# A change to a kernel

A Trainium2 kernel in raw Bass. Each change is traced through the code before it is run; then its result is given, and at the end why.

## The inputs

From the reference program:

~~~python
D_MODEL = 1024
BATCH = 1
SEQ = 512
DEPTH = 2
PLE_DIM = 256
N_EVEN = (DEPTH + 1) // 2
N_ODD = DEPTH // 2
A_WIDTH = D_MODEL // 2
A_GROUPS = 4
A_GROUP_DIM = A_WIDTH // A_GROUPS
A_CHUNK = 128
B_HEADS = 4
B_HEAD_DIM = (D_MODEL // 2) // B_HEADS
B_WIDTH = B_HEADS * B_HEAD_DIM
B_CONV = 4
B_CHUNK = 64
C_HEADS = 8
C_HEAD_DIM = D_MODEL // (2 * C_HEADS)
C_VALUE_DIM = 2 * C_HEAD_DIM
Q_BLOCK = 128
D_FF = 4 * D_MODEL
EVEN_IN = 2 * A_WIDTH + 4 * B_WIDTH + 2 * B_HEADS
NORM_EPS = 1e-6
RES_SCALE = 0.5
N_MIXERS = 2
N_GLA = (DEPTH + 1) // 2
N_NSA = DEPTH // 2
ROPE_THETA = 10000.0
NEG = -1e30
BIG = 1e9
GLA_HEADS = 4
GLA_DK = D_MODEL // 2 // GLA_HEADS
GLA_DV = D_MODEL // GLA_HEADS
GLA_QK = GLA_HEADS * GLA_DK
GLA_V = GLA_HEADS * GLA_DV
GLA_GATE_RANK = 16
GLA_GATE_NORMALIZER = 16.0
GLA_CHUNK = 64
GLA_IN = 2 * GLA_QK + GLA_V + GLA_GATE_RANK + GLA_V
NSA_HEADS = 16
NSA_GROUPS = 4
NSA_HPG = NSA_HEADS // NSA_GROUPS
NSA_DH = D_MODEL // NSA_HEADS
CMP_BLOCK = 32
def setup_inputs(seed=0):
    out = dict(first_inputs(seed))
    for name, value in second_inputs(seed + 1).items():
        if name != "x":
            out[name + "_2"] = value
    return out
def setup_inputs(seed=0):
    import zlib
    import numpy as np
    out = dict(_drawn_inputs(seed))
    spreads = {}
    factors = {'ln_ple': 3.231,
     'gla_b_gk_2': 8.0,
     'nsa_b_gate_2': 8.0,
     'nsa_pe_k_2': 52.506,
     'nsa_pe_v_2': 6.289}
    for name, (base, spread) in spreads.items():
        noise = np.random.default_rng([zlib.crc32(name.encode()), seed]).standard_normal(out[name].shape)
        drawn = base * np.exp(spread * noise) if base else spread * noise
        out[name] = __import__('jax').numpy.asarray(drawn.astype(out[name].dtype))
    for name, factor in factors.items():
        out[name] = (out[name] * factor).astype(out[name].dtype)
    return out
~~~

## The kernel

This version passes the check below. Parts that the changes do not touch are left out, as marked.

~~~python
import math
from contextlib import ExitStack
import numpy as np
import concourse.bass as bass
from concourse import mybir
F32 = mybir.dt.float32
I32 = mybir.dt.int32
U32 = mybir.dt.uint32
FR = mybir.dt.float32r
BF = mybir.dt.bfloat16
ALU = mybir.AluOpType
ACT = mybir.ActivationFunctionType
AX = mybir.AxisListType
NEG = -1.0e30
EPS = 1e-6
# ... lines 16 to 22 stand in the diff
N_CM, N_CN, N_BD, N_IR, N_INV, N_N2 = 0, 128, 256, 260, 264, 266
def constants():
    p = np.arange(128)
    j, i = p[:, None], p[None, :]
    c = np.zeros((128, C_N), np.float32)
# ... lines 28 to 32 left out
    g = np.zeros((128, G_N), np.float32)
    g[:, G_US:G_US + 128] = j < i
    for k in range(6):
        w = 2 ** k
        m = (j // (2 * w) == i // (2 * w)) & (j // w % 2 == 1) & (i // w % 2 == 0)
# ... lines 38 to 43 stand in the diff
    l = np.zeros((128, L_N), np.float32)
    l[:, L_M:L_M + 128] = (j <= i) & (j // 64 == i // 64)
    l[:, L_R:L_R + 512] = np.arange(512)[None, :] % 64 != 0
    n = np.zeros((128, N_N), np.float32)
    n2 = np.zeros((128, N_N2), np.float32)
    n[:, N_NM:N_NM + 512] = np.where(x <= j, 0, NEG)
    def rot(src):
        m = np.zeros((128, 128), np.float32)
# ... lines 52 to 76 left out
def weight_plan(I):
# ... lines 78 to 80 left out
    def F(w, c0, c1):
        plan.extend(("F", rows(w)[:, 0:8, c:c + 256]) for c in range(c0, c1, 256))
# ... lines 83 to 87 left out
        def up(q):
            F(I["w_mlp1"][i], 1024 * q, 1024 * q + 1024)
# ... lines 90 to 100 left out
    S(w, 3072, 3080)
# ... lines 102 to 109 stand in the diff
    ple(0)
    w = I["w_qkv_o"][0]
    for c in (0, 256):
        F(w, c, c + 256)
        F(w, 1024 + c, 1024 + c + 256)
    T(w, 2048, 3072)
    for c in (512, 768):
        F(w, c, c + 256)
        F(w, 1024 + c, 1024 + c + 256)
# ... lines 119 to 139 left out
    def wait_ge(self, *a, **k):
        return self
# ... lines 142 to 146 left out
        self.do, self.name, self.seen, self.made, self.table = do, name, {}, 0, "ln_exp"
    def wait_ge(self, sem, n):
        if sem is not None and self.seen.get(sem.name, 0) < n:
            self.seen[sem.name] = n
            self.do.wait_ge(sem, n)
# ... lines 152 to 162 left out
    def up(self, name, *event, by=1):
        self.n[name] = self.n.get(name, 0) + by
        if event:
            self.put(event, name, self.n[name])
        return self.sem(name), by
# ... lines 168 to 170 left out
    def at(self, *event):
        if not self.known:
            return None, 0
        name, n = self.value[event]
        return self.sem(name), n
# ... lines 176 to 179 left out
class Banks:
# ... lines 181 to 185 left out
    def take(self, *job, keep=False, bank=None):
# ... lines 187 to 197 left out
    def drop(self, *job):
        self.kept.discard(self.where[job][0])
    def empty(self, *job):
        b, n = self.where[job]
        return self.book.sem(f"bank{b}_read"), n - 1
    def filled(self, *job):
        return self.book.sem(f"bank{self.where[job][0]}_full"), 1
    def full(self, *job):
        b, n = self.where.get(job, (0, 1))
        return self.book.sem(f"bank{b}_full"), n
    def read(self, *job):
        return self.book.sem(f"bank{self.where[job][0]}_read"), 1
    def free(self, *job):
        b, n = self.where.get(job, (0, 1))
        return self.book.sem(f"bank{b}_read"), n
EVEN, MLP0, PLE0, ODD, MLP1, PLE1, GLA, NSA = range(8)
# ... lines 214 to 269 left out
    before = None
# ... lines 271 to 274 left out
        before = kind, pair
# ... lines 276 to 280 left out
def bass_decoder_pair(nc, I, K, out):
    with ExitStack() as ctx:
# ... lines 283 to 285 left out
        ps = Banks(book)
        up, at, now = book.up, book.at, book.now
        H = sb("H", [128, 4, 1024])
        XH = sb("XH", [128, 8, 512], FR)
        XL = sb("XL", [128, 8, 512], FR)
        NR, NS_ = 2, 3
        RAW = sb("RAW", [128, NR, 2048])
        WH = sb("WH", [128, NS_, 1024], FR)
        WL = sb("WL", [128, NS_, 1024], FR)
        with nc.sbuf_tensor("HP", [128, 2, 2, 8, 512], FR) as HP:
            pass
        with nc.sbuf_tensor("PP0", [128, 20480], F32):
            with nc.sbuf_tensor("PP", [128, 2, 2, 512], FR) as PP:
                pass
        AR = sb("AR", [128, 12, 2048])
        CS = sb("CS", [128, 1152])
        XN = sb("XN", [128, 2, 1024])
        TM = sb("TM", [128, 4, 512])
        CB = sb("CB", [128, C_N])
        COL = sb("COL", [128, 158])
        ST = sb("ST", [128, 304])
        PSUM = ctx.enter_context(nc.psum_tensor("PSUM", [128, 8, 512], F32))
        PS = [PSUM[:, i, :] for i in range(8)]
        IDT = CB[:, C_ID:C_ID + 128]
        ONE = CB[:, C_ONE:C_ONE + 128]
        UTR = CB[:, C_U:C_U + 128]
        EPSC = CB[:, C_EPS:C_EPS + 1]
        LNQC = CB[:, C_LNQ:C_LNQ + 1]
# ... lines 314 to 317 left out
        def slot(i, n=1):
            return AR[:, i:i + n, :].rearrange("p a b -> p (a b)")
# ... lines 320 to 322 left out
        def b1(ap, n):
            return ap.unsqueeze(1).broadcast_to([ap.shape[0], n, ap.shape[1]])
        def b2(ap, n):
            return ap.unsqueeze(2).broadcast_to([ap.shape[0], ap.shape[1], n])
        def quad(ap):
            return ap.rearrange("p (h t) -> p h t", h=4)
        turn = turns()
        tm_at = {name: i for i, (name, _) in enumerate(turn)}
        def tm(*name):
            return TM[:, tm_at[name] % 4, :]
        def tm_clear(*name):
            if tm_at[name] < 4:
                return None, 0
            kind, *job = turn[tm_at[name] - 4][1]
            if kind == "full":
                return ps.full(*job)
            if kind == "free":
                return ps.free(*job)
            return at(kind, *job)
        def bank(*job):
            return PS[ps.where[job][0]]
        def tt(x, o, a, b, op):
            return x.do.tensor_tensor(o, a, b, op)
        def ts(x, o, a, s1, s2, op0, op1=None):
            if op1 is None:
                return x.do.tensor_scalar(o, a, s1, None, op0)
            return x.do.tensor_scalar(o, a, s1, s2, op0, op1)
        def stt(x, o, a, s, b, op0, op1):
            return x.do.scalar_tensor_tensor(out=o, in0=a, scalar=s, in1=b, op0=op0, op1=op1)
        def act(a, o, i, func, **kw):
            if func in (ACT.Ln, ACT.Exp):
                if a.table != "ln_exp":
                    a.do.preload_act_table_set("natural_log_exp_and_others")
                a.table = "ln_exp"
            elif func not in (ACT.Square, ACT.Copy, ACT.Abs, ACT.Relu):
                a.table = func
            return a.do.activation(o, i, func, **kw)
        def step(x, instruction):
            instruction.then_inc(*up(x.name + "_step"))
            x.wait_ge(*now(x.name + "_step"))
# ... lines 363 to 369 left out
        first_part = {}
# ... lines 371 to 374 left out
        def part_views(j):
# ... lines 376 to 386 left out
            hi = WH[:, j % NS_, 0:k * c].rearrange("p (k n) -> p k n", k=k)
# ... lines 388 to 394 left out
        def act_weights(a, upto):
            while a.made <= upto and a.made < len(parts):
                j = a.made
                r, hi, _ = part_views(j)
                a.wait_ge(*at("raw", parts[j][0]))
                if j >= NS_:
                    a.wait_ge(*at("used", j - NS_))
                a.do.copy(hi, r).then_inc(*up("w_hi", "w_hi", j))
                a.made += 1
        def dve_weights(v, upto):
            while v.made <= upto and v.made < len(parts):
                j = v.made
                r, hi, lo = part_views(j)
                v.wait_ge(*at("w_hi", j))
                tt(v, lo, r, hi.bitcast(F32), ALU.subtract).then_inc(*up("w_lo", "w", j))
                u, i, n = parts[j]
                if i == n - 1:
                    book.same(("raw_split", u), ("w", j))
                v.made += 1
        def part(p, kind):
# ... lines 415 to 417 left out
            _, hi, lo = part_views(j)
# ... lines 419 to 430 left out
        def several(p, job, items, bank=None):
# ... lines 432 to 436 left out
        def turned(p, job, items, bank=None):
# ... lines 438 to 444 left out
        def feat_slowly(p, job, n, bank, count, before=0):
# ... lines 446 to 463 left out
        def feat(p, job, n, kind="F", keep=False):
# ... lines 465 to 493 left out
        def toks(p, tag, ready, n_parts=4, kind="T", xs=None, tail=False, head=False, mid=(), after=None,
                 tiles=(0, 1, 2, 3), banks=(None,) * 4, often=False):
# ... lines 496 to 529 left out
        def normed(n):
            def ready(p, j, t):
                p.wait_ge(*at("xl", n, t, 1))
            return ready
# ... lines 534 to 604 left out
        def rest_of_x(x, n, t, h):
            x.wait_ge(*at("x_hi", n, t, h))
            hi = XH[:, 4 * h:4 * h + 4, 128 * t:128 * t + 128]
# ... lines 608 to 641 left out
        def pe_mlp(p, l):
# ... lines 643 to 649 left out
            def down(q, c):
                last = q == 3
                toks(p, ("down", l, q, c), hid_ready(l, q), xs=(HP[:, q % 2, 0], HP[:, q % 2, 1]), tail=last and c == 1,
                     after=(lambda t: pe_ready(p, n + 1, t)) if last and c else None)
# ... lines 654 to 699 left out
        def dve_mlp(v, l):
            n = (MLP0, MLP1)[l]
            def up_(q):
                for m in range(8):
# ... lines 704 to 708 left out
                    hi = HP[:, q % 2, 0, m, :]
# ... lines 710 to 726 left out
            for k in range(2):
                v.wait_ge(*at("p_hi", l, k))
                hi = PP[:, 0, k, :]
# ... lines 730 to 741 left out
        def pe_ple(p, l):
# ... lines 743 to 747 left out
            def after(t):
# ... lines 749 to 808 left out
                    dve_weights(v, j + 6)
# ... lines 810 to 815 stand in the diff
        def nv(i):
            return slot(i).rearrange("p (n h t) -> p n h t", n=4, h=4)
        GR, BR, KB, QN, KN, VT = hv(0), hv(1), hv(2), hv(3), hv(4), hv(5)
        QKV = (QN, KN, VT)
        QKV_LATER = [(j, m) for j in range(3) for m in range(4)][2:]
        EZ = slot(6).rearrange("p (m t) -> p m t", m=4)
        UT = slot(7).rearrange("p (m t) -> p m t", m=4)
# ... lines 823 to 828 left out
        mu, va = slot(9)[:, 1536:1552], slot(9)[:, 1552:1568]
        VB, KD, AT, QK, Y = nv(9), nv(10), nv(11), nv(1), nv(0)
        XY = slot(8).rearrange("p (n s h t) -> p n s h t", n=4, s=2, h=4)
        M = slot(5)[:, 0:1024].rearrange("p (n h t) -> p n h t", n=4, h=4)
# ... lines 833 to 839 stand in the diff
        def heads_of(b, l, r):
# ... lines 841 to 844 left out
        def pe_gate(p, g):
            p.wait_ge(*at("vn"))
            p.wait_ge(*ps.free("ws"))
            several(p, ("gate", g), lambda b: [
                (b[:, 128 * n:128 * n + 128], VG[:, n, 128 * g:128 * g + 128], WT[:, g, :]) for n in range(4)])
        def pe_l2(p, j, ms):
            for m in ms:
                p.wait_ge(*at("sq", j, m))
                several(p, ("l2", j, m), lambda b: [(b[:, :], ONE, tm("sq", j, m))])
# ... lines 854 to 860 left out
        def pe_even(p):
# ... lines 862 to 865 left out
            feats_first(p, [("es",), ("qkv", 0, 0), ("qkv", 0, 1)], EVEN, "SFF",
                        [lambda: pe_turn(p, EVEN, 2), lambda: pe_turn(p, EVEN, 3), rows_turned])
            p.wait_ge(*ps.free("es"))
            turned(p, ("few_t", "e"), lambda b: [
                (b[:, 8 * t:8 * t + 8], tm("few", "e")[0:8, 128 * t:128 * t + 128]) for t in range(4)])
            def decay_sums():
                p.wait_ge(*at("g"))
                several(p, ("gc",), lambda b: [(b[:, 0:16], UTR, gg)])
            def after(t):
                if t == 0:
                    pe_row(p, "g", 2)
                elif t == 1:
# ... lines 878 to 884 stand in the diff
                if i < 3:
                    pe_row(p, "b", 1 + i)
# ... lines 887 to 910 stand in the diff
                for _ in range(n):
                    next(pieces)
            beside(3)
            for n in range(4):
# ... lines 915 to 928 stand in the diff
                    p.wait_ge(*ps.free("m", lv, n))
                    several(p, ("xy", lv, n), lambda b: [
# ... lines 931 to 937 stand in the diff
                several(p, ("m", 6, n), lambda b: [(b[l, 64 * h:64 * h + 64], AT[u, n, h, l], XY[u, n, 0, h, :])
                                                   for h in range(4)])
            for n in range(4):
                p.wait_ge(*ps.free("m", 6, n))
# ... lines 942 to 954 stand in the diff
                        p.wait_ge(*at("w", w))
                        m = chain(p, bank(*job)[:, :], three(lambda k: (XH[:, 2 * i + k, cs], XL[:, 2 * i + k, cs]),
# ... lines 957 to 963 stand in the diff
                            m.then_inc(*up("w_used", "used", w))
                    yield
            products = [x for c in range(2) for x in [gm(c)] * 4]
            def gm_product():
                next(products.pop(0))
            def head_norm(n):
# ... lines 970 to 975 stand in the diff
                    p.wait_ge(*at("kg"))
                    several(p, ("ks", n), lambda b: heads_of(b, lambda h: KB[:, h, n, :], lambda h: SS[:, h, :]))
                    gm_product()
                    p.wait_ge(*ps.free("ks", n))
                p.wait_ge(*at("y_zero"))
                p.wait_ge(*at("y_diagonal", n))
# ... lines 982 to 1006 stand in the diff
            for c in range(2):
                toks(p, ("eo", c), heads_ready, 2, xs=(XH[:, 4:8, :], XL[:, 4:8, :]), tail=True,
                     after=(lambda t: pe_ready(p, MLP0, t)) if c else None)
        def act_row(a, w, n):
            a.wait_ge(*ps.full("row", w, n))
            a.do.copy((GR if w == "g" else BR)[:, :, n, :], quad(bank("row", w, n)[:, :])).then_inc(*ps.read("row", w, n))
        def act_squares(a, j, ms):
            for m in ms:
                a.wait_ge(*at("qkv", j, m))
                a.wait_ge(*tm_clear("sq", j, m))
                act(a, tm("sq", j, m), QKV[j][:, m, :, :].rearrange("p n t -> p (n t)"), ACT.Square).then_inc(
                    *up("sq", "sq", j, m))
        def act_l2(a, j, ms):
            for m in ms:
                x = tm("sq", j, m)
                a.wait_ge(*ps.full("l2", j, m))
                act(a, x, bank("l2", j, m)[:, :], ACT.Ln, bias=EPSC).then_inc(*ps.read("l2", j, m))
                a.wait_ge(*ps.free("l2", j, m))
                bias = {"bias": LNQC} if j == 0 else {}
                act(a, x, x, ACT.Exp, scale=-0.5, **bias).then_inc(*up("l2_scale", "l2_scale", j, m))
        def act_decays(a, n):
            a.wait_ge(*at("decay_diff", n))
            act(a, DT[2 * (n % 2)], DT[2 * (n % 2)], ACT.Exp).then_inc(*up("decay", "decay", n))
        def act_even(a):
            j = first_part["es",]
            act_weights(a, j + 3)
            a.wait_ge(*ps.full("few_t", "e"))
            pv = bank("few_t", "e")[:, 0:32].rearrange("p (n a h) -> p n a h", n=4, a=2)
            act(a, v4(beta), pv[:, :, 0, :], ACT.Sigmoid).then_inc(*up("beta", "beta"))
            a.wait_ge(*ps.free("few_t", "e"))
            step(a, act(a, e1, gy, ACT.Abs))
            step(a, act(a, e1, e1, ACT.Exp, scale=-1.0))
            act(a, e1, e1, ACT.Ln, bias=ONEC).then_inc(*up("soft", "soft"))
            a.wait_ge(*at("a_log"))
            act(a, ST[:, 12:16], ST[:, 12:16], ACT.Exp).then_inc(*up("soft", "a_exp"))
            def conv(j, m):
# ... lines 1043 to 1045 left out
                act(a, y, bank("qkv", j, m)[:, :], ACT.Copy, scale=col(R_CV + 36 + 4 * j + m)).then_inc(
# ... lines 1047 to 1058 left out
            for t in range(4):
# ... lines 1060 to 1063 left out
                elif t == 1:
# ... lines 1065 to 1067 left out
                    act(a, v4(gr), GR[:, :, :, 127].rearrange("p h n -> p n h"), ACT.Exp).then_inc(*up("ec", "gl"))
# ... lines 1069 to 1071 left out
            def z_gate(m):
                a.wait_ge(*ps.full("ez", m))
                act(a, EZ[:, m, :], bank("ez", m)[:, :], ACT.Silu).then_inc(*ps.read("ez", m))
                act_weights(a, first_part["ez", m] + 3)
            def gate(m):
                a.wait_ge(*ps.full("eu", m))
                a.wait_ge(*tm_clear("gu", m))
                act(a, tm("gu", m), bank("eu", m)[:, :], ACT.Gelu_apprx_tanh).then_inc(*ps.read("eu", m))
                act_weights(a, first_part["eu", m] + 3)
            for i, (j, m) in enumerate(QKV_LATER):
# ... lines 1082 to 1159 stand in the diff
                    if c:
# ... lines 1161 to 1164 left out
        def dve_row(v, w, n):
            v.wait_ge(*at("g"))
            v.wait_ge(*at("beta"))
            v.wait_ge(*tm_clear("row", w, n))
            src, base = (gg, UTR) if w == "g" else (beta, IDT)
            tt(v, quad(tm("row", w, n)), b1(base, 4), b2(v4(src)[:, n, :], 128), ALU.mult).then_inc(*up("row", "row", w, n))
        def dve_gate(v, g):
            v.wait_ge(*ps.full("gate", g))
            v.wait_ge(*at("bs"))
            stt(v, quad(UT[:, g, :]), quad(bank("gate", g)[:, :]), col(R_VG + g), b1(BS[:, 128 * g:128 * g + 128], 4),
                ALU.mult, ALU.add).then_inc(*ps.read("gate", g))
        def dve_l2(v, j, ms):
            for m in ms:
                x = QKV[j][:, m, :, :].rearrange("p n t -> p (n t)")
                v.wait_ge(*at("l2_scale", j, m))
                tt(v, x, x, tm("sq", j, m), ALU.mult).then_inc(*up("l2", "l2", j, m))
        def dve_token_form(v, name, n, dst, sc):
            v.wait_ge(*ps.full(name, n))
            v.wait_ge(*ps.free("gate", 3))
            v.wait_ge(*at("ec"))
# ... lines 1185 to 1223 stand in the diff
            pv = bank("few_t", "e")[:, 0:32].rearrange("p (n a h) -> p n a h", n=4, a=2)
            tt(v, v4(gy), pv[:, :, 1, :], b1(ST[:, 8:12], 4), ALU.add).then_inc(*ps.read("few_t", "e"))
# ... lines 1226 to 1228 left out
            stt(v, v4(gg), v4(gy), -1.0, b1(ST[:, 12:16], 4), ALU.mult, ALU.mult).then_inc(*up("g", "g"))
# ... lines 1230 to 1246 left out
            v.do.tensor_copy(gc, bank("gc")[:, 0:16]).then_inc(*ps.read("gc"))
# ... lines 1248 to 1260 left out
            def gate(m):
                v.wait_ge(*ps.free("eu", m))
                v.wait_ge(*ps.free("gate", m))
                tt(v, UT[:, m, :], UT[:, m, :], tm("gu", m), ALU.mult).then_inc(*up("ut", "ut", m))
                dve_weights(v, first_part["eu", m] + 3)
            for i, (j, m) in enumerate(QKV_LATER):
# ... lines 1267 to 1269 left out
                if i == 0:
                    v.wait_ge(*ps.free("ev", 3))
                    step(v, v.do.tensor_reduce(mu, vg, AX.X, ALU.add))
                    ts(v, mu, mu, 1.0 / 128, None, ALU.mult).then_inc(*up("v_mean", "v_mean"))
                elif i == 2:
# ... lines 1275 to 1308 stand in the diff
                    m = tt(v, M[:, n, :, :], bank("m", lv, n)[:, 0:256].rearrange("p (h t) -> p h t", h=4),
                           b1(LM[lv], 4), ALU.mult)
                    m.then_inc(*ps.read("m", lv, n))
                if lv <= 4:
                    dve_token_form(v, "kd", lv - 1, KD, ec)
                for n in range(4):
                    v.wait_ge(*ps.full("xy", lv, n))
                    v.wait_ge(*at("y0", n))
# ... lines 1317 to 1325 stand in the diff
                    tt(v, slot(2), slot(2), slot(0), ALU.mult).then_inc(*up("kg", "kg"))
                if lv == 3:
                    v.wait_ge(*ps.full("qk", 3))
# ... lines 1329 to 1334 stand in the diff
                tt(v, XL[:, g, :], UT[:, g, :], hi.bitcast(F32), ALU.subtract).then_inc(*up("gm_lo", "gm_lo", g))
            def gm_add(c, t):
                o = H[:, t, 512 * c:512 * c + 512]
                v.wait_ge(*ps.full("eg", c, t))
                tt(v, o, o, bank("eg", c, t)[:, :], ALU.add).then_inc(*ps.read("eg", c, t))
# ... lines 1340 to 1378 stand in the diff
                    o = H[:, t, 512 * c:512 * c + 512]
                    v.wait_ge(*ps.full("eo", c, t))
                    v.wait_ge(*ps.free("eg", c, t))
# ... lines 1382 to 1387 left out
        def pool_even(g):
            g.wait_ge(*at("xl", EVEN, 3, 1))
            load(g, "c_gdn", ("c_gdn",), CS[:, 0:G_N], K["c_gdn"])
# ... lines 1391 to 1395 left out
            tt(g, vg, vg, b2(mu, 128), ALU.subtract).then_inc(*up("centred", "centred"))
            g.wait_ge(*at("v_scale"))
# ... lines 1398 to 1406 stand in the diff
        lam, qg, sg = ST[:, 8:12], ST[:, 12:13], ST[:, 13:14]
# ... lines 1408 to 1432 left out
        def pe_odd(p):
# ... lines 1434 to 1486 left out
            toks(p, ("oo", 0), odd_ready, mid=[lambda i=i: round_(i) for i in range(NO, LAST_ROUND + 1)], often=True,
                 banks=(0, 1, 2, 3))
# ... lines 1489 to 1698 left out
        def dve_out_add(v, i, t):
            Y, _ = out_slots(i)
# ... lines 1701 to 2033 left out
        F = slot(9).rearrange("p (l g c) -> p l g c", l=16, g=4)
# ... lines 2035 to 2272 left out
            def z_gate(m):
                z = NZ[:, m, :]
                a.wait_ge(*ps.full("nz", m))
                a.wait_ge(*ps.full("cmp", 1, 1))
                step(a, act(a, z, bank("nz", m)[:, :], ACT.Exp, scale=-1.0))
                step(a, act(a, z, z, ACT.Ln, bias=ONEC))
                act(a, z, z, ACT.Exp, scale=-1.0).then_inc(*up("nz_sig", "nz_sig", m))
                act_weights(a, first_part["nz", m] + 3)
# ... lines 2281 to 2425 left out
            def z_gate(m):
                z = NZ[:, m, :]
                v.wait_ge(*at("nz_sig", m))
                tt(v, z, bank("nz", m)[:, :], z, ALU.mult).then_inc(*ps.read("nz", m))
                dve_weights(v, first_part["nz", m] + 3)
# ... lines 2431 to 2668 left out
    arrays, I, K = {}, {}, {}
# ... lines 2670 to 2672 left out
        I[name] = nc.dram_tensor(f"in_{name}_dram", a.shape, _mybir.dt.from_np(a.dtype), kind="ExternalInput").ap()
# ... lines 2674 to 2680 left out
~~~

## The check

Each version is built for the chip and then run in the instruction-level simulator with its race detector on. The run must end, and the outputs must be finite and agree with the reference within bounds. A version can fail by a data race, a semaphore race, a deadlock, NaN or inf, wrong values, a read of memory that it has not written, or a refusal by the build. The simulator fills memory that was never written with NaN and refuses most reads of bytes that still belong to an earlier tile.

## Change 1, to the kernel above

~~~diff
--- before.py
+++ after.py
@@ -16,7 +16,7 @@
 LAM_INIT = 0.8 - 0.6 * math.exp(-0.3)
 C_ID, C_ONE, C_U, C_EPS, C_LNQ = 0, 128, 256, 384, 385
 C_N = 386
-G_US, G_LM, G_L0T, G_N = 0, 128, 448, 512
+G_US, G_LM, G_L0T, G_ID, G_N = 0, 128, 448, 512, 576
 A_B, A_K, A_N = 0, 512, 640
 L_M, L_R, L_N = 0, 128, 640
 N_NM, N_P, N_DA, N_DB, N_N = 0, 512, 640, 896, 1152
@@ -38,6 +38,7 @@
         at = G_LM + 64 * (k - 1) if k else G_L0T
         for b in (slice(0, 64), slice(64, 128)):
             g[b, at:at + 64] = m[b, b] if k else m.T[b, b]
+            g[b, G_ID:G_ID + 64] = np.eye(64)
     x = np.arange(512)[None, :] - 384
     b = np.where(x <= j, (x - j).astype(np.float32), np.float32(NEG)).astype(np.float32)
     b = np.concatenate([b, (j // 64 == i // 64).astype(np.float32)], 1)
@@ -102,8 +103,8 @@
     F(w, 1024, 1280)
     T(w, 512, 1024)
     F(w, 1280, 2560)
+    F(w, 0, 512)
     F(w, 2560, 3072)
-    F(w, 0, 512)
     T(I["w_out_e"][0], 0, 1024, 0, 4)
     T(I["w_out_e"][0], 0, 1024, 4, 8)
     mlp(0)
@@ -810,6 +811,7 @@
         UST = CS[:, G_US:G_US + 128]
         LM = [None] + [CS[:, G_LM + 64 * k:G_LM + 64 * k + 64] for k in range(5)]
         L0T = CS[:, G_L0T:G_L0T + 64]
+        IDC = CS[:, G_ID:G_ID + 64]
         HALVES = slice(0, 64), slice(64, 128)
         def hv(i):
             return slot(i).rearrange("p (h n t) -> p h n t", h=4, n=4)
@@ -833,7 +835,7 @@
         SS = quad(slot(7)[:, 0:512])
         RR = [quad(slot(5)[:, 1024 * i:1024 * i + 512]) for i in range(2)]
         VN = [quad(slot(5)[:, 1024 * i + 512:1024 * i + 1024]) for i in range(2)]
-        DT = [XN[:, 0, 0:512], XN[:, 0, 512:1024], XN[:, 1, 0:512], XN[:, 1, 512:1024]]
+        DT = [quad(XN[:, n // 2, 512 * (n % 2):512 * (n % 2) + 512]) for n in range(4)]
         beta, gy, e1, gg, gc, ec, gr = (ST[:, 16 + 16 * i:32 + 16 * i] for i in range(7))
         def v4(ap):
             return ap.rearrange("p (n h) -> p n h", n=4)
@@ -878,7 +880,7 @@
                     pe_row(p, "g", 3)
                 elif t == 3:
                     pe_row(p, "b", 0)
-            toks(p, ("ev",), normed(EVEN), after=after,
+            toks(p, ("ev",), normed(EVEN), after=after, banks=(0, 1, 2, 3),
                  mid=[decay_sums, lambda: pe_row(p, "g", 0), lambda: pe_row(p, "g", 1)])
             for i, (j, m) in enumerate(QKV_LATER):
                 feat(p, ("qkv", j, m), EVEN)
@@ -887,24 +889,22 @@
                 if i == 2:
                     p.wait_ge(*at("ws"))
                     turned(p, ("ws",), lambda b: [(b[:, 128 * g:128 * g + 128], WS[:, g, :]) for g in range(4)])
-                if i in (3, 4):
-                    pe_l2(p, 0, (2 * i - 6, 2 * i - 5))
-                elif i == 6:
-                    pe_gate(p, 0)
-                elif i == 7:
-                    for g in range(1, 4):
+                if i in (2, 3):
+                    pe_l2(p, 0, (2 * i - 4, 2 * i - 3))
+                elif i in (7, 8):
+                    pe_l2(p, 1, (2 * i - 14, 2 * i - 13))
+                if i in (8, 9):
+                    for g in (2 * i - 16, 2 * i - 15):
                         pe_gate(p, g)
-                elif i in (8, 9):
-                    pe_l2(p, 1, (2 * i - 16, 2 * i - 15))
-            feat(p, ("ez", 0), EVEN)
+            feat(p, ("eu", 0), EVEN)
             for n in range(4):
                 p.wait_ge(*at("qkv", 2, 3))
                 pe_token_form(p, "vb", n, VT)
-            feat(p, ("ez", 1), EVEN)
+            feat(p, ("eu", 1), EVEN)
             for n in range(4):
                 pe_products(p, n)
             def dense():
-                for job in [("ez", 2), ("ez", 3)] + [("eu", m) for m in range(4)]:
+                for job in [("eu", 2), ("eu", 3)] + [("ez", m) for m in range(4)]:
                     yield from feat_slowly(p, job, EVEN, None, 8)
             pieces = dense()
             def beside(n):
@@ -915,14 +915,14 @@
                 p.wait_ge(*at("y0", n))
                 several(p, ("m0", n), lambda b: [(b[c, 64 * h:64 * h + 64], XY[c, n, 1, h, :], IDT[c, c])
                                                  for h in range(4) for c in HALVES])
-            beside(1)
+            beside(2)
             for lv in range(1, 6):
                 for n in range(4):
                     p.wait_ge(*(ps.free("m0", n) if lv == 1 else ps.free("xy", lv - 1, n)))
                     several(p, ("m", lv, n), lambda b: [(b[c, 64 * h:64 * h + 64], AT[c, n, h, c], XY[c, n, 0, h, :])
                                                         for h in range(4) for c in HALVES])
-                beside(1)
                 if lv <= 4:
+                    beside(1)
                     p.wait_ge(*at("l2", 1, 3))
                     pe_token_form(p, "kd", lv - 1, KN)
                 for n in range(4):
@@ -931,7 +931,8 @@
                         x for h in range(4) for c in HALVES for x in (
                             (b[c, 64 * h:64 * h + 64], XY[c, n, 1, h, :], M[c, n, h, :]),
                             (b[c, 256 + 64 * h:320 + 64 * h], M[c, n, h, :], XY[c, n, 1, h, :]))])
-                beside(2 if lv < 5 else 1)
+                if lv <= 4:
+                    beside(3 if lv == 1 else 2)
             u, l = HALVES
             for n in range(4):
                 p.wait_ge(*ps.free("xy", 5, n))
@@ -942,13 +943,12 @@
                 several(p, ("yu", n), lambda b: [(b[u, 64 * h:64 * h + 64], M[l, n, h, :], XY[l, n, 1, h, :])
                                                  for h in range(4)])
             def gm(c):
-                for t in range(4):
-                    ps.take("eg", c, t, keep=True)
                 got = [part(p, "T") for _ in range(2)]
                 first_part["eg", c] = got[0][0]
                 for t in range(4):
                     job = ("eg", c, t)
                     cs = slice(128 * t, 128 * t + 128)
+                    ps.take(*job)
                     p.wait_ge(*ps.empty(*job))
                     p.wait_ge(*at("gm_lo", 3))
                     for i, (w, hi, lo) in enumerate(got):
@@ -957,7 +957,6 @@
                                                        lambda k: (hi[:, k, :], lo[:, k, :]), 2), i == 0, i == 1)
                         if i == 1:
                             m.then_inc(*ps.filled(*job))
-                            ps.drop(*job)
                             if t == 3:
                                 book.put(("used", w), f"bank{ps.where[job][0]}_full", ps.where[job][1])
                         elif t == 3:
@@ -970,6 +969,21 @@
                 p.wait_ge(*at("head", n))
                 several(p, ("hn", n), lambda b: [(b[:, :], ONE, tm("head", n))])
                 ps.drop("o", n)
+            def carried(n):
+                ps.take("o", n, keep=True)
+                p.wait_ge(*ps.empty("o", n))
+                p.wait_ge(*at("qd"))
+                if n:
+                    for h in range(4):
+                        p.do.matmul(bank("o", n)[:, 128 * h:128 * h + 128], SS[:, h, :], QN[:, h, n, :], start=h == 0,
+                                    stop=False, skip_group_check=True)
+            def within(n):
+                p.wait_ge(*at("qk_decayed", n))
+                for h in range(4):
+                    m = p.do.matmul(bank("o", n)[:, 128 * h:128 * h + 128], VN[n % 2][:, h, :], QK[:, n, h, :],
+                                    start=n == 0 and h == 0, stop=True, skip_group_check=True)
+                m.then_inc(*ps.filled("o", n))
+            gm_product()
             for n in range(4):
                 if n:
                     p.wait_ge(*ps.free("sn", n - 1))
@@ -982,25 +996,15 @@
                 p.wait_ge(*ps.free("yu", n))
                 several(p, ("vn", n), lambda b: heads_of(
                     b, lambda h: Y[:, n, h, :], lambda h: (RR[n % 2] if n else VB[:, n, :, :])[:, h, :]))
-                if n < 3:
-                    gm_product()
-                if n:
-                    head_norm(n - 1)
+                carried(n)
                 p.wait_ge(*ps.free("vn", n))
                 if n < 3:
                     p.wait_ge(*ps.free("kd", n))
                     several(p, ("sn", n), lambda b: heads_of(b, lambda h: KD[:, n, h, :], lambda h: VN[n % 2][:, h, :]))
-                b = ps.take("o", n, keep=True)
-                p.wait_ge(*ps.empty("o", n))
-                p.wait_ge(*at("qd"))
-                for h in range(4):
-                    o = PS[b][:, 128 * h:128 * h + 128]
-                    if n:
-                        p.do.matmul(o, SS[:, h, :], QN[:, h, n, :], start=True, stop=False)
-                    m = p.do.matmul(o, VN[n % 2][:, h, :], QK[:, n, h, :], start=n == 0, stop=True)
-                m.then_inc(*ps.filled("o", n))
-            while products:
                 gm_product()
+                if n:
+                    head_norm(n - 1)
+                within(n)
             head_norm(3)
             def heads_ready(p, j, t):
                 p.wait_ge(*at("hx", t))
@@ -1082,78 +1086,81 @@
                 conv(j, m)
                 if i < 3:
                     act_row(a, "b", 1 + i)
-                if i in (1, 2):
-                    act_squares(a, 0, (2 * i - 2, 2 * i - 1))
+                if i == 1:
+                    act_squares(a, 0, range(4))
                 elif i == 3:
                     a.wait_ge(*at("centred"))
                     act(a, sq, vg, ACT.Square).then_inc(*up("v_squared", "v_squared"))
-                elif i in (4, 5):
-                    act_l2(a, 0, (2 * i - 8, 2 * i - 7))
-                    if i == 5:
-                        a.wait_ge(*at("v_var"))
-                        step(a, act(a, va, va, ACT.Ln, scale=1.0 / 128, bias=EPSC))
-                        act(a, va, va, ACT.Exp, scale=-0.5).then_inc(*up("v_scale", "v_scale"))
-                elif i in (6, 7):
-                    act_squares(a, 1, (2 * i - 12, 2 * i - 11))
-                    act_decays(a, i - 6)
+                elif i == 4:
+                    act_l2(a, 0, range(4))
+                    for n in range(4):
+                        act_decays(a, n)
+                    a.wait_ge(*at("v_var"))
+                    step(a, act(a, va, va, ACT.Ln, scale=1.0 / 128, bias=EPSC))
+                    act(a, va, va, ACT.Exp, scale=-0.5).then_inc(*up("v_scale", "v_scale"))
+                elif i == 6:
+                    act_squares(a, 1, range(4))
                 elif i == 9:
-                    act_l2(a, 1, (0, 1))
-            z_gate(0)
-            act_l2(a, 1, (2, 3))
-            z_gate(1)
-            act_decays(a, 2)
-            act_decays(a, 3)
-            z_gate(2)
+                    act_l2(a, 1, range(4))
+                    a.wait_ge(*at("gl"))
+                    act(a, slot(0), slot(0), ACT.Exp).then_inc(*up("decayed", "decayed"))
+            gate(0)
+            gate(1)
+            for n in range(4):
+                a.wait_ge(*ps.full("qk", n))
+                a.do.copy(QK[:, n, :, :], quad(bank("qk", n)[:, :])).then_inc(*ps.read("qk", n))
+            gate(2)
             for n in range(4):
                 a.wait_ge(*ps.full("m0", n))
                 a.do.copy(XY[:, n, 0, :, :], bank("m0", n)[:, 0:256].rearrange("p (h t) -> p h t", h=4)).then_inc(
                     *ps.read("m0", n))
-            a.wait_ge(*at("gl"))
-            a.wait_ge(*at("decay_strict", 3))
-            act(a, slot(0), slot(0), ACT.Exp).then_inc(*up("decayed", "decayed"))
-            z_gate(3)
+            gate(3)
             for m in range(4):
-                gate(m)
+                z_gate(m)
             u, l = HALVES
+            for g in range(4):
+                a.wait_ge(*at("ut", g))
+                a.wait_ge(*ps.full("ez", 3))
+                a.do.copy(XH[:, g, :], UT[:, g, :]).then_inc(*up("gm_hi", "gm_hi", g))
             a.wait_ge(*at("qd"))
             for n in range(4):
                 a.wait_ge(*ps.free("xy", 5, n))
                 a.do.copy(Y[u, n, :, u], XY[u, n, 1, :, :])
                 a.do.copy(Y[l, n, :, l], XY[l, n, 1, :, :]).then_inc(*up("y_diagonal", "y_diagonal", n))
-                a.wait_ge(*ps.full("m", 6, n))
-                a.do.copy(M[l, n, :, :], bank("m", 6, n)[l, 0:256].rearrange("p (h t) -> p h t", h=4)).then_inc(
-                    *ps.read("m", 6, n))
-            for n in range(4):
                 a.wait_ge(*ps.full("yu", n))
                 act(a, Y[u, n, :, l], bank("yu", n)[u, 0:256].rearrange("p (h t) -> p h t", h=4), ACT.Copy,
                     scale=-1.0).then_inc(*ps.read("yu", n))
-            for g in range(4):
-                a.wait_ge(*at("ut", g))
-                a.wait_ge(*ps.full("eu", 3))
-                a.do.copy(XH[:, g, :], UT[:, g, :]).then_inc(*up("gm_hi", "gm_hi", g))
-            def head_norm(n):
+            def head_square(n):
+                a.wait_ge(*ps.full("o", n))
+                a.wait_ge(*tm_clear("head", n))
+                act(a, tm("head", n), bank("o", n)[:, :], ACT.Square).then_inc(*up("head", "head", n))
+            def head_scale(n):
                 x = tm("head", n)
                 a.wait_ge(*ps.full("hn", n))
                 act(a, x, bank("hn", n)[:, :], ACT.Ln, scale=1.0 / 128, bias=EPSC).then_inc(*ps.read("hn", n))
                 a.wait_ge(*ps.free("hn", n))
                 act(a, x, x, ACT.Exp, scale=-0.5).then_inc(*up("head_scale", "head_scale", n))
-                c = slice(128 * n, 128 * n + 128)
+            def head_half(n):
                 a.wait_ge(*ps.free("o", n))
-                a.do.copy(XH[:, 4:8, c], quad(x)).then_inc(*up("hx_hi", "hx_hi", n))
+                a.do.copy(XH[:, 4:8, 128 * n:128 * n + 128], quad(tm("head", n))).then_inc(*up("hx_hi", "hx_hi", n))
             for n in range(4):
-                if n == 2:
-                    act_weights(a, first_part["eg", 0] + 4)
                 a.wait_ge(*ps.full("vn", n))
                 if n == 0:
                     a.wait_ge(*ps.full("yu", 3))
                 a.do.copy(VN[n % 2], quad(bank("vn", n)[:, :])).then_inc(*ps.read("vn", n))
                 if n:
-                    head_norm(n - 1)
-                a.wait_ge(*ps.full("o", n))
-                a.wait_ge(*tm_clear("head", n))
-                act(a, tm("head", n), bank("o", n)[:, :], ACT.Square).then_inc(*up("head", "head", n))
+                    head_square(n - 1)
+                if n == 2:
+                    act_weights(a, first_part["eg", 0] + 4)
+                if n > 1:
+                    head_half(n - 2)
+                if n:
+                    head_scale(n - 1)
+            head_square(3)
             act_weights(a, first_part["eg", 1] + 4)
-            head_norm(3)
+            head_half(2)
+            head_scale(3)
+            head_half(3)
             for c in range(2):
                 j = first_part["eo", c]
                 for t in range(4):
@@ -1185,39 +1192,31 @@
             tt(v, dst[:, n, :, :], quad(bank(name, n)[:, :]), b2(v4(sc)[:, n, :], 128), ALU.mult).then_inc(
                 *ps.read(name, n))
         def dve_decays(v, n):
-            d, d2 = quad(DT[2 * (n % 2)]), quad(DT[2 * (n % 2) + 1])
-            if n >= 2:
-                v.wait_ge(*ps.free("qk", n - 2))
             v.wait_ge(*at("gl"))
             for h in range(4):
-                m = ts(v, d[:, h, :], GR[:, h, n, :], v4(gc)[:, n, h:h + 1], 0.0, ALU.subtract, ALU.min)
+                m = ts(v, DT[n][:, h, :], GR[:, h, n, :], v4(gc)[:, n, h:h + 1], 0.0, ALU.subtract, ALU.min)
             m.then_inc(*up("decay_diff", "decay_diff", n))
+        def dve_strict(v, n):
             v.wait_ge(*at("decay", n))
-            tt(v, d2, d, b1(UST, 4), ALU.mult).then_inc(*up("decay_strict", "decay_strict", n))
+            tt(v, AT[:, n, :, :], DT[n], b1(UST, 4), ALU.mult).then_inc(*up("decay_strict", "decay_strict", n))
         def dve_products(v, n):
-            d, d2 = quad(DT[2 * (n % 2)]), quad(DT[2 * (n % 2) + 1])
             v.wait_ge(*ps.full("at", n))
             v.wait_ge(*at("decay_strict", n))
-            tt(v, AT[:, n, :, :], quad(bank("at", n)[:, :]), d2, ALU.mult).then_inc(*ps.read("at", n))
+            tt(v, AT[:, n, :, :], quad(bank("at", n)[:, :]), AT[:, n, :, :], ALU.mult).then_inc(*ps.read("at", n))
             v.wait_ge(*ps.free("at", n))
             y = XY[:, n, 1, :, :]
-            for i, c in enumerate(HALVES):
+            for c in HALVES:
                 x = tt(v, y[c], AT[c, n, :, c], b1(L0T[c], 4), ALU.mult)
             step(v, x)
-            for c in HALVES:
-                x = tt(v, y[c], b1(IDT[c, c], 4), y[c], ALU.subtract)
-            x.then_inc(*up("y0", "y0", n))
-            v.wait_ge(*ps.full("qk", n))
-            v.wait_ge(*at("decay_causal", n))
-            tt(v, QK[:, n, :, :], quad(bank("qk", n)[:, :]), d, ALU.mult).then_inc(*ps.read("qk", n))
+            tt(v, y, b1(IDC, 4), y, ALU.subtract).then_inc(*up("y0", "y0", n))
         def dve_even(v):
             v.wait_ge(*ps.full("columns"))
             v.do.tensor_copy(COL[:, 8:126], bank("columns")[:, 8:126]).then_inc(*ps.read("columns"))
             v.wait_ge(*ps.free("columns"))
-            dve_weights(v, first_part["es",] + 3)
             v.wait_ge(*ps.full("es"))
             v.wait_ge(*tm_clear("few", "e"))
             v.do.tensor_copy(tm("few", "e")[0:8, :], bank("es")[0:8, :]).then_inc(*ps.read("es"))
+            dve_weights(v, first_part["es",] + 3)
             v.wait_ge(*ps.full("few_t", "e"))
             v.wait_ge(*at("beta"))
             v.wait_ge(*at("dt"))
@@ -1275,34 +1274,35 @@
                     step(v, v.do.memset(WT, 0.0))
                     v.wait_ge(*ps.full("ws"))
                     v.do.copy_predicated(WT, b1(UTR, 4).bitcast(U32), quad(bank("ws")[:, :])).then_inc(*ps.read("ws"))
+                elif i == 3:
+                    for n in range(4):
+                        dve_decays(v, n)
                 elif i == 4:
                     v.wait_ge(*at("v_squared"))
                     v.do.tensor_reduce(va, sq, AX.X, ALU.add).then_inc(*up("v_var", "v_var"))
                 elif i == 5:
-                    dve_l2(v, 0, (0, 1))
-                elif i == 6:
-                    dve_l2(v, 0, (2, 3))
-                    dve_decays(v, 0)
-                elif i == 7:
+                    dve_l2(v, 0, range(4))
+                elif i in (6, 7):
+                    for n in (2 * i - 12, 2 * i - 11):
+                        dve_strict(v, n)
+                elif i == 9:
                     dve_gate(v, 0)
-                    dve_decays(v, 1)
-                elif i == 8:
-                    for g in range(1, 4):
-                        dve_gate(v, g)
-            dve_l2(v, 1, (0, 1))
-            dve_weights(v, first_part["ez", 0] + 3)
-            dve_l2(v, 1, (2, 3))
+                    dve_gate(v, 1)
+            dve_gate(v, 2)
+            dve_gate(v, 3)
+            dve_l2(v, 1, range(4))
             v.wait_ge(*at("l2", 1, 3))
             v.wait_ge(*ps.free("row", "b", 3))
             tt(v, slot(2), slot(4), slot(1), ALU.mult).then_inc(*up("kb", "kb"))
+            dve_weights(v, first_part["eu", 0] + 3)
             for n in range(4):
                 dve_token_form(v, "vb", n, VB, beta)
-            dve_weights(v, first_part["ez", 1] + 3)
+            gate(0)
+            dve_weights(v, first_part["eu", 1] + 3)
             for n in range(4):
-                if n >= 2:
-                    dve_decays(v, n)
                 dve_products(v, n)
-            dve_weights(v, first_part["ez", 2] + 3)
+            gate(1)
+            gate(2)
             for lv in range(1, 6):
                 for n in range(4):
                     v.wait_ge(*ps.full("m", lv, n))
@@ -1317,9 +1317,9 @@
                     tt(v, XY[:, n], XY[:, n], bank("xy", lv, n)[:, :].rearrange("p (s h t) -> p s h t", s=2, h=4),
                        ALU.subtract).then_inc(*ps.read("xy", lv, n))
                 if lv == 1:
-                    dve_weights(v, first_part["ez", 3] + 3)
-                else:
-                    gate(lv - 2)
+                    gate(3)
+                elif lv <= 4:
+                    dve_weights(v, first_part["ez", lv - 2] + 3)
                 if lv == 2:
                     v.wait_ge(*at("decayed"))
                     v.wait_ge(*ps.full("at", 3))
@@ -1329,6 +1329,13 @@
                     tt(v, slot(3), slot(3), slot(0), ALU.mult).then_inc(*up("kg", "qd"))
                     v.wait_ge(*at("qd"))
                     v.do.memset(Y[HALVES[1], :, :, HALVES[0]], 0.0).then_inc(*up("y_zero", "y_zero"))
+                if lv == 4:
+                    dve_weights(v, first_part["ez", 3] + 3)
+            l = HALVES[1]
+            for n in range(4):
+                v.wait_ge(*ps.full("m", 6, n))
+                v.do.tensor_copy(M[l, n, :, :], bank("m", 6, n)[l, 0:256].rearrange("p (h t) -> p h t", h=4)).then_inc(
+                    *ps.read("m", 6, n))
             for g in range(4):
                 v.wait_ge(*at("gm_hi", g))
                 hi = XH[:, g, :]
@@ -1340,39 +1347,43 @@
                 if t == 3:
                     dve_weights(v, first_part["eg", c] + 4)
             adds = [(c, t) for c in range(2) for t in range(4)]
-            def head_norm(n):
+            def head_gain(n):
                 x = quad(tm("head", n))
                 c = slice(128 * n, 128 * n + 128)
                 v.wait_ge(*at("head_scale", n))
                 v.wait_ge(*ps.free("ez", 3))
                 step(v, stt(v, x, x, col(R_OG), EZ[:, :, c], ALU.mult, ALU.mult))
                 tt(v, x, quad(bank("o", n)[:, :]), x, ALU.mult).then_inc(*ps.read("o", n))
+            def head_rest(n):
+                c = slice(128 * n, 128 * n + 128)
                 v.wait_ge(*at("hx_hi", n))
                 hi = XH[:, 4:8, c]
-                tt(v, XL[:, 4:8, c], x, hi.bitcast(F32), ALU.subtract).then_inc(*up("hx_lo", "hx", n))
+                tt(v, XL[:, 4:8, c], quad(tm("head", n)), hi.bitcast(F32), ALU.subtract).then_inc(*up("hx_lo", "hx", n))
+            gm_add(*adds.pop(0))
             for n in range(4):
                 if n:
                     v.wait_ge(*ps.full("ks", n))
                     v.wait_ge(*ps.free("vb", n))
                     tt(v, RR[n % 2], VB[:, n, :, :], quad(bank("ks", n)[:, :]), ALU.subtract).then_inc(*ps.read("ks", n))
                     gm_add(*adds.pop(0))
-                if n < 3:
-                    gm_add(*adds.pop(0))
-                if n:
-                    head_norm(n - 1)
                 if n == 0:
                     v.wait_ge(*ps.full("sn", n))
                     v.do.tensor_copy(SS, quad(bank("sn", n)[:, :])).then_inc(*ps.read("sn", n))
                 elif n < 3:
-                    v.wait_ge(*ps.full("o", n))
+                    v.wait_ge(*ps.full("sn", n))
                     v.wait_ge(*ps.free("sn", n - 1))
                     for h in range(4):
                         m = stt(v, SS[:, h, :], SS[:, h, :], v4(gr)[:, n, h:h + 1], bank("sn", n)[:, 128 * h:128 * h + 128],
                                 ALU.mult, ALU.add)
                     m.then_inc(*ps.read("sn", n))
-            while adds:
                 gm_add(*adds.pop(0))
-            head_norm(3)
+                if n > 1:
+                    head_rest(n - 2)
+                if n:
+                    head_gain(n - 1)
+            head_rest(2)
+            head_gain(3)
+            head_rest(3)
             for c in range(2):
                 j = first_part["eo", c]
                 for t in range(4):
@@ -1398,9 +1409,12 @@
             g.wait_ge(*at("centred"))
             tt(g, vg, vg, b2(va, 128), ALU.mult).then_inc(*up("vn", "vn"))
             for n in range(4):
-                d = quad(DT[2 * (n % 2)])
                 g.wait_ge(*at("decay_strict", n))
-                tt(g, d, d, b1(UTR, 4), ALU.mult).then_inc(*up("decay_causal", "decay_causal", n))
+                tt(g, DT[n], DT[n], b1(UTR, 4), ALU.mult).then_inc(*up("decay_causal", "decay_causal", n))
+            for n in range(4):
+                g.wait_ge(*ps.free("qk", n))
+                g.wait_ge(*at("decay_causal", n))
+                tt(g, QK[:, n, :, :], QK[:, n, :, :], DT[n], ALU.mult).then_inc(*up("qk_decayed", "qk_decayed", n))
         BLK = CS[:, A_K:A_K + 128]
         DL = slot(11)[:, 0:256].rearrange("p (a d) -> p a d", a=4)
         DP = slot(11)[:, 256:384].rearrange("p (a d) -> p a d", a=2)
~~~

### Trace

1. The hunks in order.
   - `G_ID` widens `c_gdn` to 576 columns, and `IDC` reads CS[:,512:576].
   - The plan moves `F(w,0,512)` before `F(w,2560,3072)`.
   - `DT` becomes four separate decay tiles in XN.
   - The `ev` toks get banks 0 to 3.
   - The l2, gate, eu and ez jobs are reordered, and so are the `beside` counts.
   - `gm` takes its banks one at a time.
   - `o` is split into `carried` and `within`.
   - ACT gets batched squares and l2, QK copies, the new gate order and split head stages.
   - DVE gets early decays, strict factors in AT, M copies for level 6, SS waiting on `sn`, and split head stages.
   - Pool multiplies QK by DT and raises `qk_decayed`.

2. Constants. Is IDC written before it is read? `load(g, "c_gdn", ..., CS[:, 0:G_N], ...)` grows with G_N to 576, inside CS's 1152 columns. Both halves receive `np.eye(64)`. In `tt(v, y, b1(IDC, 4), y, ...)` all shapes are [128,4,64]. The two half writes of y before it are followed by `step`. This closes.

3. Weight order. The plan now gives columns 0:512 (u) before 2560:3072 (z). PE runs eu0, eu1, then the generator eu2, eu3, ez0 to ez3, so the weights match. The old nexts were 3+1+5+(4·2+1)=18. The new ones are 3+2+4+3+2+2+2=18, three per job. eu2 ends at `beside(3)`, eu3 after the level 1 `beside(1)`, and ez0 to ez3 end at levels 1 to 4.

4. Can weights deadlock?
   - DVE `dve_weights(eu0+3)` needs ACT `gate(0)`, which needs eu0 full and a clear TM slot. DVE's l2 for j=1 comes earlier.
   - `eu1+3` is ez0, `eu2+3` is ez1, and `eu3+3` is ez2, made at level 1 after `gate(3)`.
   - ez3 is made at level 2 (`ez0+3`) and is used at PE level 4.
   - `ez3+3`, at DVE level 4, needs ez3 full. PE issues that after xy4, whose reads precede it on DVE.

   No cycle appears.

5. Decays. `dve_decays` at i=3 writes XN after `gl`. That event follows the g rows on PE, which follow the X turns, so the old XN reads have ended. ACT exponentiates DT after `decay_diff`, DVE takes the strict product after `decay`, and Pool overwrites DT after `decay_strict`. The exp of slot(0) no longer waits for `decay_strict` 3. The last GR readers before it are the four `dve_decays`, and ACT waited for all four `decay_diff` events at i=4, so it is ordered.

6. AT is nv(11) and is now written at i=6 and 7, before the gates. Does something live in slot 11 then? mu and va sit at slot 9 columns 1536 and up. The places of `vg`, `sq`, WS, WT and BS are in left-out lines. If slot 11 holds `sq`, its last read is `v_var` at DVE i=4. The printed lines show no overlap, so this stays a residual risk.

7. QK is slot 1, formerly BR. ACT writes it after `ps.full("qk", n)`. DVE's `kb` product reads slot(1) and feeds the KB tile behind those PE products. Pool waits for `ps.free("qk", n)` and `decay_causal`, and touches SBUF only. PE waits for `qk_decayed`. All three orders are closed by named events.

8. PSUM accumulation in `o`. For n≥1, `start=h == 0` clears the bank's written bits, and h=1 to 3 overwrite where bits are clear. `within` then has start False and adds. The Trainium skill's PSUM page gives exactly this rule, bits cleared for the whole 2 KiB bank. For n=0, `carried` issues no matmul and `within` starts at h=0 only. Between the halves the bank is kept, so no other group's start enters it.

9. Loop counts. PE gm products: 1 before, 4 once per trip, 3 with ks, so 8. DVE `gm_add`: 1+4+3=8. By trip 1 both reach 4 and by trip 2 both reach 6. `gm` takes, fills and yields once per t, so dropping `keep` leaves no open group.

10. Bank waits, run with an eight-bank cycle. Trip 2's sn2 may land on o0's bank and wait for `head_gain(0)`. That closes DVE trip 1 and needs `head_scale(0)`, which needs hn0, issued before. Trip 3's o3 may land on o1's bank and wait for `head_gain(1)` in DVE trip 2. ACT trip 2 runs `head_half(0)` and then `head_scale(1)`, and their inputs precede PE's trip 3. It drains.

11. State buffers. SS is overwritten after `ps.full("sn", n)`. `carried(n)` and ks precede sn on PE, and the Trainium skill's TensorE page states that matmuls complete in program order. VN[0] is rewritten after vn2 is full, behind `within(0)`. VN[1] is rewritten after vn3, behind `within(1)`. M's lower half is now written by DVE after m6 is full, and VN[0] over M waits for `ps.full("yu", 3)`.

12. XH[:, g] is overwritten after `ps.full("ez", 3)`, which is now the last reader of the normed X. `head_half` follows it on ACT, and `head_rest` follows `hx_hi`. No reader is left behind.

13. TM slots. Squares (0,2) and (0,3) now sit at ACT i=1, where they may wait for rows b2 and b3. PE issues row b3 at i=2 with weights made ahead. Where DVE issues that row's TM write, and `turns()`, are in left-out lines. If DVE wrote it only after its i=2 conv, and that conv waited on ACT, a cycle would exist. The printed lines do not show one.

14. Remaining l2 work. PE's l2 for j=0 at i=2,3 is read at ACT i=4. The j=1 jobs at i=7,8 are read at i=9. gate2 and gate3 may reuse l2 banks, and ACT i=9 frees those without needing the gates. The forced `ev` banks wait on earlier readers issued before toks.

15. Weighing. The riskiest new access is the accumulation into `o` split around other work, closed by the kept bank and the single `start` at h=0. The residual doubts are the TM order at ACT i=1 and slot 11. Neither gives a fault from printed lines, so the forecast is that the version passes.

Verdict before the run: it passes the check (chance of passing: 75 in 100).

### Result

The version failed with a data race.

~~~text
RaceCondition: Single-core race (core 0)
READ(XN) without proper synchronization with prior op WRITE(XN) which is Activation instruction #88, but this READ is only synchronized with Activation instructions through #86.
Prior Instruction I-11422 : ACT Activation wait:S[decay_diff]>=1 out=[dt.float32@XN_set:[[2048, 128], [1, 512]]] in=[dt.float32@XN_set:[[2048, 128], [1, 512]], 0, 1, 0] func=ActivationFunctionType.Exp  update:S[decay]++1
Current Instruction I-11426 : ACT Activation wait:S[decay_diff]>=3 out=[dt.float32@XN_set:[[2048, 128], [1, 512]]] in=[dt.float32@XN_set:[[2048, 128], [1, 512]], 0, 1, 0] func=ActivationFunctionType.Exp  update:S[decay]++1
~~~

## Trying a fix

Both operations in the message are ACT Exp activations on XN: #88 waits for `decay_diff` 1, so it is n=0, and the reader waits for 3, so it is n=2. The change gives each n its own `DT[n]`, and `dve_decays`, `dve_strict` and Pool use that index. The unchanged `act_decays` still uses `DT[2 * (n % 2)]`: n=0 and n=2 both exponentiate tile 0, n=1 takes tile 2, and tiles 1 and 3 get none. The repair must index `DT[n]`; a wait would leave wrong values. A second slip stands in the order of weights. PE's ks2 trip starts `gm(1)`, whose second part is ez3+4. ACT has made only ez3+3, and makes the next after `ps.full("vn", 2)`, which PE issues later. ACT must make it before that wait, as formerly.

~~~diff
--- before.py
+++ after.py
@@ -1031,5 +1031,5 @@
         def act_decays(a, n):
             a.wait_ge(*at("decay_diff", n))
-            act(a, DT[2 * (n % 2)], DT[2 * (n % 2)], ACT.Exp).then_inc(*up("decay", "decay", n))
+            act(a, DT[n], DT[n], ACT.Exp).then_inc(*up("decay", "decay", n))
         def act_even(a):
             j = first_part["es",]
@@ -1145,4 +1145,6 @@
                 a.do.copy(XH[:, 4:8, 128 * n:128 * n + 128], quad(tm("head", n))).then_inc(*up("hx_hi", "hx_hi", n))
             for n in range(4):
+                if n == 2:
+                    act_weights(a, first_part["eg", 0] + 4)
                 a.wait_ge(*ps.full("vn", n))
                 if n == 0:
@@ -1151,6 +1153,4 @@
                 if n:
                     head_square(n - 1)
-                if n == 2:
-                    act_weights(a, first_part["eg", 0] + 4)
                 if n > 1:
                     head_half(n - 2)
~~~

Each decay tile now has one writer chain: DVE, ACT, DVE's read, Pool. The moved weights need `used` of ez3+2, supplied by the fourth `gm` product in PE trip 1, before `vn` 2, and ACT's `head_scale(0)` comes before them, so that wait drains. The message shows that ACT got past its i=1 squares. What can still fail is a left-out tenant of slot 11 or a bank order. Neither shows a fault in printed lines, so passing is likely. Chance of passing: 77 in 100.

The patched version passed the check.

The run confirms that the two hunks together pass the check; neither was run alone, so the deadlock rests on reading, and the patched version was not run on a chip. The patch cures the index fault. It gives up one part of the change: ACT again makes the weights up to `first_part["eg", 0] + 4` before it waits for `vn` 2.

## Why change 1 failed

The rule is that a read after a write on one engine needs an order on the write's completion, by its own wait, by an explicit drain or through a chain of waits on another engine; the message applies it. Before the change DVE waited `at("decay", n)` in `dve_decays(v, n)` before it rewrote the tile for n + 2.

A chip would be harmed too (not run): `dve_strict` for n = 1 and n = 3 reads tiles that no exponential touched, on any schedule.

The second fault's rule: work that an engine makes after a wait must not be needed by what raises that wait.

The trace in hindsight. Step 5 went wrong: "ACT exponentiates DT after `decay_diff`". It did not take the index from the line in `act_decays`, which is printed but stands outside the diff, and assumed that it followed the new four-tile `DT`. Step 1 listed the redefinition without its remaining users. Running n = 0 to 3 gives 0, 2, 0, 2 against `DT[n]` in `dve_decays`, `dve_strict` and Pool.

Step 7 names the orders around `QK` but not the values: Pool's product takes DT[1] and DT[3] without their exponential.

Step 3 totals 18 correctly, but its new terms are wrong: the `beside` counts are 3, then 2, then 1+3 at level 1 and 1+2 at levels 2, 3 and 4, that is 3+2+4+3+3+3 = 18.

Steps 4 and 10 missed the second fault, which the failing run did not reach. Step 9 counts four products by the end of trip 1, so the fifth, beside `ks` in trip 2, starts `gm(1)` before PE issues `vn` 2. Setting that beside ACT's order at n == 2 shows each engine waiting for the other. By that reading "No cycle appears" and "It drains" are false for the failing version; the patched version makes the weights before the wait.

Step 2 asked whether `IDC` is written before it is read, but checked only sizes and values and named no wait on `c_gdn`. The printed lines show none before the read. The patched version adds none and passed, so the run found no race there; the order likely comes from a left-out line.

Step 15 named two doubts, neither of which is the reported fault.

To carry over. When a change redefines a list of buffers or its length, find every printed use of that name, unchanged lines included, and run its index for each trip. Where an index repeats and either use writes, name the wait, explicit drain or chain of waits that orders the second use after the first, even on one engine (two PE matmuls, which complete in program order, apart, unless they write one PSUM bank and quadrant from different row tiles of one tiling mode).
